# Tail of a fused matmul and rotary kernel: moving part of the last two groups' additions to accumulating DMAs and re-cutting the last group's PSUM units

A Trainium2 kernel in Tile, reviewed for correctness before it was run.

## The reference

~~~python
import numpy as np
def setup_inputs():
    batch, seq, hidden, n_heads = (16, 512, 768, 12)
    head_dim = hidden // n_heads
    return {'x': np.random.randn(batch, seq, hidden).astype(np.float32), 'weight': np.random.randn(hidden, hidden).astype(np.float32), 'cos': np.random.randn(seq, head_dim).astype(np.float32), 'sin': np.random.randn(seq, head_dim).astype(np.float32), 'n_heads': n_heads}
def reference(x: np.ndarray, weight: np.ndarray, cos: np.ndarray, sin: np.ndarray, n_heads: int) -> np.ndarray:
    batch, seq, hidden = x.shape
    head_dim = hidden // n_heads
    y = np.matmul(x, weight)
    y = y.reshape(batch, seq, n_heads, head_dim)
    y1, y2 = (y[..., :head_dim // 2].copy(), y[..., head_dim // 2:].copy())
    cos_exp = cos[np.newaxis, :, np.newaxis, :].copy()
    sin_exp = sin[np.newaxis, :, np.newaxis, :].copy()
    cos1, cos2 = (cos_exp[..., :head_dim // 2].copy(), cos_exp[..., head_dim // 2:].copy())
    sin1, sin2 = (sin_exp[..., :head_dim // 2].copy(), sin_exp[..., head_dim // 2:].copy())
    out1 = y1 * cos1 - y2 * sin1
    out2 = y2 * cos2 + y1 * sin2
    out = np.concatenate([out1, out2], axis=-1)
    return out.reshape(batch, seq, hidden).astype(np.float32)
import numpy as _np_drawn
_drawn = setup_inputs
def setup_inputs():
    _np_drawn.random.seed(54217700)
    return _drawn()
~~~

## The kernel before

This version passed the check below.

~~~python
from contextlib import ExitStack
import numpy as np
import concourse.bass as bass
import concourse.tile as tile
from concourse import mybir
from concourse.bass import ds, ts
from concourse._compat import with_exitstack
FP32 = mybir.dt.float32
FP16 = mybir.dt.float16
MULT = mybir.AluOpType.mult
ADD = mybir.AluOpType.add
class Flow:
    def __init__(self, nc, tc):
        self.nc, self.tc = nc, tc
        self.eng = {
            "pe": nc.tensor, "dve": nc.vector, "act": nc.scalar,
            "pool": nc.gpsimd, "sp": nc.sync,
        }
        self.sems, self.count, self.known = {}, {}, {}
        self.wrote, self.readby = {}, {}
        self.seen = {e: {} for e in self.eng}
    def sem(self, name):
        if name not in self.sems:
            self.sems[name] = self.tc.alloc_semaphore("f_" + name)
            self.count[name] = 0
        return self.sems[name]
    def do(self, e, make, reads=(), writes=(), dma=None, tick=True, after=0):
        need = {}
        for k in reads:
            for s, v in self.wrote.get(k, {}).items():
                need[s] = max(need.get(s, 0), v)
        for k in writes:
            for d in (self.wrote, self.readby):
                for s, v in d.get(k, {}).items():
                    need[s] = max(need.get(s, 0), v)
        if e == "pe":
            need.pop("pe", None)
            if after:
                need["pe"] = after
        waits = self.settle(e, need)
        for s, v in waits[:-1]:
            self.eng[e].wait_ge(self.sem(s), v)
        i = make(self.eng[e])
        if waits:
            s, v = waits[-1]
            i.wait_op(self.sem(s), v, "sem-ge")
        name, step = (dma, 16) if dma else (e, 1)
        self.sem(name)
        at = self.count[name] + step
        if tick or dma:
            i.then_inc(self.sems[name], step)
            self.count[name] = at
            self.known[name, at] = dict(self.seen[e])
        for k in reads:
            d = self.readby.setdefault(k, {})
            d[name] = max(d.get(name, 0), at)
        for k in writes:
            self.wrote[k] = {name: at}
            self.readby[k] = {}
        return i
    def settle(self, e, need):
        seen = self.seen[e]
        left = [(s, v) for s, v in need.items() if seen.get(s, 0) < v]
        out = []
        for s, v in left:
            if any(
                (t, u) != (s, v) and self.known.get((t, u), {}).get(s, 0) >= v
                for t, u in left
            ):
                continue
            out.append((s, v))
        for s, v in left:
            seen[s] = max(seen.get(s, 0), v)
            for t, u in self.known.get((s, v), {}).items():
                seen[t] = max(seen.get(t, 0), u)
        return out
    def finish(self, e, keys):
        need = {}
        for k in keys:
            for d in (self.wrote, self.readby):
                for s, v in d.get(k, {}).items():
                    need[s] = max(need.get(s, 0), v)
        for s, v in self.settle(e, need):
            self.eng[e].wait_ge(self.sem(s), v)
@with_exitstack
def kernel_body(
    ctx: ExitStack,
    tc: tile.TileContext,
    x: bass.AP,
    weight: bass.AP,
    cos: bass.AP,
    sin: bass.AP,
    n_heads: int,
    out: bass.AP,
):
    ctx.enter_context(tc.tile_critical(no_gpsimd_drain=True))
    nc = tc.nc
    f = Flow(nc, tc)
    do = f.do
    P = nc.NUM_PARTITIONS
    B, S, H = x.shape
    NH = int(n_heads)
    D = H // NH
    HD = D // 2
    R = 32
    NQ = P // R
    NT = H // (2 * P)
    SB = S // P
    QB = 4
    NG = B * SB // QB
    NTILE = QB * NG
    CHUNKS = [(t, e) for t in range(NT) for e in range(2)]
    LAST = NG - 1
    BLOCKS = {}
    for g in range(5, 15):
        BLOCKS[g, 1] = "pool" if g % 2 == 0 and g >= 4 else "sp"
    def sbuf(name, shape, dt):
        return nc.alloc_sbuf_tensor(name, shape, dt).ap()
    NX, NB, NBH, NC, NCP, NXT, NXP, NOV = 10, 3, 3, 5, 2, 8, 4, 4
    ident = sbuf("ident", [P, P], FP16)
    cold = sbuf("cold", [P, 512], FP16)
    sin_sb = sbuf("sin_sb", [P, SB, D], FP32)
    csn = sbuf("csn", [P, 2, SB, D], FP32)
    w_raw = sbuf("w_raw", [P, NT, 2, H], FP32)
    w_sb = sbuf("w_sb", [P, NT, 2, H], FP16)
    xs_b = [sbuf(f"xs{i}", [P, H], FP32) for i in range(NX)]
    xb_b = [sbuf(f"xb{i}", [P, 2 * H], FP32) for i in range(NB)]
    xh_b = [sbuf(f"xh{i}", [P, 2 * H], FP16) for i in range(NBH)]
    xc_b = [sbuf(f"xc{i}", [P, H], FP16) for i in range(NC)]
    xd_b = [sbuf(f"xd{i}", [P, 2 * H], FP16) for i in range(NCP)]
    xt_b = [sbuf(f"xt{i}", [P, NT, 2, P], FP16) for i in range(NXT)]
    xp_b = [sbuf(f"xp{i}", [P, 2 * H], FP16) for i in range(NXP)]
    tq_mem = sbuf("tq", [P, 6144], FP32)
    w_flat = w_raw.rearrange("p t e n -> p (t e n)")
    W_HOME = [f"wr{t}{h}" for t, h in CHUNKS]
    def products(at, n, lo, hi):
        mem, base, name = (tq_mem, at, "tq") if at < 6144 else (w_flat, at - 6144, "tw")
        keys = {f"{name}{c // 256}" for j in range(2)
                for c in range(base + j * n + lo, base + j * n + hi, 256)}
        v = mem[:, base : base + 2 * n].rearrange("p (j n) -> p j n", j=2)
        return v[:, :, lo:hi], sorted(keys)
    HOMES0, HOMES, HOMESL = (0, 1024, 3072, 4096), (6144, 0, 3072), (0, 1024, 2048, 3072, 4096, 5120)
    ov_b = [sbuf(f"ov{i}", [P, QB * H], FP32) for i in range(NOV)]
    py = nc.alloc_psum_tensor("py", [P, 6 * 512], FP32).ap()
    pt2 = nc.alloc_psum_tensor("pt", [P, 2, 512], FP32).ap()
    pt_b = [pt2[:, i] for i in range(2)]
    HP = P // 2
    def ring(name, n, state={}):
        k = state.get((id(f), name), 0)
        state[id(f), name] = k + 1
        return k % n
    def copy(e, o, i_):
        return lambda eng: (
            eng.copy(out=o, in_=i_) if e == "act" else eng.tensor_copy(out=o, in_=i_)
        )
    def where(i):
        g, s = divmod(i, QB)
        return QB * (g // SB) + s, g % SB
    def pair_of(i):
        return i // QB, (i % QB) // 2
    def is_block(i):
        return pair_of(i) in BLOCKS
    xs, xc, xT = {}, {}, {}
    def load(i, e="sp"):
        b, r = where(i)
        k = ring("xs", NX)
        xs[i] = k
        do(e, lambda eng: eng.dma_start(
            out=xs_b[k], in_=x[b].rearrange("(p r) h -> r p h", r=SB)[r]),
            writes=[f"xs{k}"], dma=f"xs{k}")
    def load_quarter(gh, q):
        g, h = gh
        b, r = where(g * QB + 2 * h)
        e = BLOCKS[gh]
        src = x[b : b + 2].rearrange("b (j a r) (q k) -> r q a (b j) k", r=SB, a=R, q=NQ)
        if q == 0:
            xs[gh] = ring("xh", NBH) if e == "pool" else ring("xb", NB)
        k = xs[gh]
        name = f"xh{k}" if e == "pool" else f"xb{k}"
        buf = xh_b[k] if e == "pool" else xb_b[k]
        dst = buf.rearrange("p (j k) -> p j k", j=2 * NQ)
        do(e, lambda eng: eng.dma_start(out=dst[ts(q, R)], in_=src[r, q]),
           writes=[f"{name}q{q}"], dma=name)
    wv = weight.rearrange("(p t e) n -> t e p n", t=NT, e=2)
    def load_w(c, e="sp"):
        t, h = c
        do(e, lambda eng: eng.dma_start(out=w_raw[:, t, h], in_=wv[t, h]),
           writes=[f"wr{t}{h}"], dma=f"w{t}{h}")
    def cast_w(c, e):
        t, h = c
        do(e, copy(e, w_sb[:, t, h], w_raw[:, t, h]),
           reads=[f"wr{t}{h}"], writes=[f"w{t}{h}"])
    def cast(i, e):
        k = xs[i]
        c = ring("xc", NC)
        xc[i] = c
        do(e, copy(e, xc_b[c].rearrange("p (t m e) -> p t m e", t=NT, e=2),
                   xs_b[k].rearrange("p (m t e) -> p t m e", t=NT, e=2)),
           reads=[f"xs{k}"], writes=[f"xc{c}"])
    def turn(i, e):
        c = xc[i]
        k = ring("pt", 2)
        z = ring("xt", NXT)
        src = xc_b[c].rearrange("p (t m e) -> p t e m", t=NT, e=2)
        pt = pt_b[k].bitcast(FP16)[:, 0:H].rearrange("p (t e m) -> p t e m", t=NT, e=2)
        for t, h in CHUNKS:
            do("pe", lambda eng: eng.transpose(pt[:, t, h, :], src[:, t, h, :], ident),
               reads=[f"xc{c}", "ident"], writes=[f"pt{k}"], tick=(t, h) == CHUNKS[-1])
        do(e, copy(e, xt_b[z], pt), reads=[f"pt{k}"], writes=[f"xt{z}"])
        xT[i] = (lambda t, h: xt_b[z][:, t, h, :], f"xt{z}")
    def turn_rows(i, e):
        c = xc[i]
        z = ring("xt", NXT)
        src = xc_b[c].rearrange("p (t m e) -> p t e m", t=NT, e=2)
        pts = [pt_b[r].bitcast(FP16)[:, 0 : H // 2].rearrange(
            "p (t e m) -> p t e m", t=NT, e=2) for r in range(2)]
        for t, h in CHUNKS:
            for r in range(2):
                rows = ts(r, HP)
                do("pe", lambda eng: eng.transpose(
                    pts[r][:, t, h, :], src[rows, t, h, :], ident[rows, rows]),
                    reads=[f"xc{c}", "ident"], writes=[f"pt{r}"], tick=(t, h) == CHUNKS[-1])
        do(e, copy(e, xt_b[z].rearrange("p t e (r m) -> p r (t e) m", r=2),
                   pt2.bitcast(FP16)[:, :, 0 : H // 2].rearrange("p r (c m) -> p r c m", m=HP)),
           reads=["pt0", "pt1"], writes=[f"xt{z}"])
        xT[i] = (lambda t, h: xt_b[z][:, t, h, :], f"xt{z}")
    def cast_pair(gh, e="act"):
        k = xs[gh]
        c = ring("xd", NCP)
        xc[gh] = c
        do(e, copy(e, xd_b[c].rearrange("p (t j e) -> p t j e", t=NT, e=2),
                   xb_b[k].rearrange("p (j t e) -> p t j e", t=NT, e=2)),
           reads=[f"xb{k}q{q}" for q in range(NQ)], writes=[f"xd{c}"])
    def turn_pair(gh):
        g, h = gh
        z = ring("xp", NXP)
        dst = xp_b[z].bitcast(FP32)
        if BLOCKS[gh] == "pool":
            k = xs[gh]
            src = xh_b[k].bitcast(FP32).rearrange("p (j t) -> p t j", t=NT)
            rd = [f"xh{k}q{q}" for q in range(NQ)]
        else:
            c = xc[gh]
            src, rd = xd_b[c].bitcast(FP32), [f"xd{c}"]
        v = xp_b[z].rearrange("p (t m e) -> p t e m", t=NT, e=2)
        do("dve", lambda eng: eng.transpose(out=dst, in_=src), reads=rd, writes=[f"xp{z}"])
        for s in (0, 1):
            xT[g * QB + 2 * h + s] = (
                lambda t, e, s=s: v[:, t, e, ts(s, P)], f"xp{z}")
    def units(g):
        if g < LAST:
            cut = [2560] if g == LAST - 1 else []
            at = [0, 512, 1536, 2048] + cut + [3072]
            return [(c, z, py[:, c:z], [f"ps{b}" for b in range(c // 512, z // 512)],
                     "dve" if (g, c) == (LAST - 1, 2560) else "pool")
                    for c, z in zip(at, at[1:])]
        u = [(c, c + 512, py[:, c : c + 512], [f"ps{c // 512}"], "pool")
             for c in range(0, 2048, 512)]
        if g == LAST:
            for k, (home, bank) in enumerate([
                (py[:, 2048:2304], "ps4"), (py[:, 2560:2816], "ps5"),
                (pt_b[0][:, 0:256], "pt0"), (pt_b[1][:, 0:256], "pt1"),
            ]):
                c = 2048 + 256 * k
                u.append((c, c + 256, home, [bank], "pool" if k < 3 else "dve"))
        return u
    def pieces(g, s):
        out_, lo = [], s * H
        for c0, c1, ps, banks, _ in units(g):
            step = 512 if len(banks) > 1 else c1 - c0
            for k, b in enumerate(banks):
                a, z = max(lo, c0 + k * step), min(lo + H, c0 + (k + 1) * step)
                if a < z:
                    out_.append((a, z, ps[:, a - c0 : z - c0], b))
        return out_
    def mm_piece(i, piece, c, start, stop, tick):
        g, s = divmod(i, QB)
        a, z, ps, bank = piece
        get, key = xT[i]
        t, h = c
        do("pe", lambda eng: eng.matmul(
            ps, get(t, h), w_sb[:, t, h, a - s * H : z - s * H], start=start, stop=stop),
            reads=[key, f"w{t}{h}"], writes=[bank], tick=tick)
    LAG = 1024
    closed = {}
    def walk(pair, r):
        g, h = divmod(pair, 2)
        for bank in ((0, 1, 2) if r == 0 else (2, 0, 1)):
            opens = (r == 0) == (bank < 2)
            lo = h * 1536 + bank * 512
            parts = [(lo, lo + 512)] if bank != 1 else [(lo, lo + 256), (lo + 256, lo + 512)]
            for a, z in parts:
                i = g * QB + a // H
                for c in CHUNKS:
                    yield z - a, (g, i, a, z, r, c, opens,
                                  opens and (a, c) == (lo, CHUNKS[0]),
                                  c == CHUNKS[-1], z == lo + 512)
    def one(g, i, a, z, r, c, opens, start, ends, whole):
        s, rows, (t, h), bank = i % QB, ts(r, HP), c, a // 512
        get, key = xT[i]
        after = closed[g, bank] if not opens and c == CHUNKS[0] else 0
        do("pe", lambda eng: eng.matmul(
            py[:, a:z], get(t, h)[rows], w_sb[rows, t, h, a - s * H : z - s * H],
            start=start, stop=not opens and ends and whole, skip_group_check=True),
            reads=[key, f"w{t}{h}"], writes=[f"ps{bank}"], tick=ends, after=after)
        if ends and whole and opens:
            closed[g, bank] = f.count["pe"]
        if ends and whole and not opens:
            ready.setdefault(g, set()).add(bank)
    ready, roped = {}, set()
    lines = [[], []]
    at = [0, LAG]
    def both(upto):
        while True:
            n = [(at[r], r) for r in (0, 1) if lines[r]]
            if not n or min(n)[0] >= upto:
                return
            r = min(n)[1]
            cols, what = lines[r].pop(0)
            at[r] += cols
            one(*what)
            g = what[0]
            for u in units(g):
                k = g, u[0]
                if k not in roped and {b for b in range(u[0] // 512, u[1] // 512)} <= ready.get(g, set()):
                    roped.add(k)
                    rope(g, u)
    ov_of = {}
    late, between, tq_of = [], [], [0]
    def rope(g, u):
        c0, c1, ps, banks, adder = u
        w, r = c1 - c0, g % SB
        nh = w // D
        whole = 0 < g < LAST - 1 and (g, c0 // 1536) != (LAST - 2, 1)
        if adder == "dve" and g == LAST:
            k = len(late)
            tq, keys = xs_b[k][:, 0 : 2 * w].rearrange("p (j n) -> p j n", j=2), [f"xs{k}"]
        elif 0 < g < LAST:
            lo = c0 % 1536
            if lo == 0:
                tq_of[0] = HOMES[ring("tq", len(HOMES))]
            tq, keys = products(tq_of[0], 1536, lo, lo + w)
            if tq_of[0] >= 6144:
                keys = keys + W_HOME
        else:
            homes = HOMESL if g else HOMES0
            tq, keys = products(homes[ring(f"tq{g}", len(homes))], w, 0, w)
        do("dve", lambda eng: eng.tensor_tensor(
            out=tq.rearrange("p j (h d) -> p j h d", d=D),
            in0=ps.rearrange("p (h d) -> p h d", d=D)
            .unsqueeze(1).broadcast_to((P, 2, nh, D)),
            in1=csn[:, :, r, :].unsqueeze(2).broadcast_to((P, 2, nh, D)),
            op=MULT), reads=banks + ["csn"], writes=keys)
        if g not in ov_of:
            ov_of[g] = ring("ov", NOV)
        o = ov_of[g]
        if whole:
            if c0 % 1536 == 0:
                return
            c0, w = c0 - 512, 1536
            tq, keys = products(tq_of[0], 1536, 0, 1536)
        def add():
            do(adder, lambda eng: eng.tensor_tensor(
                out=ov_b[o][:, ds(c0, w)].rearrange("p (h t d) -> p h t d", t=2, d=HD),
                in0=tq[:, 0].rearrange("p (h t d) -> p h t d", t=2, d=HD),
                in1=tq[:, 1].rearrange("p (h t d) -> p h t d", t=2, d=HD)[:, :, ::-1, :],
                op=ADD), reads=[q for q in keys if q not in W_HOME], writes=[f"ov{o}c{c}" for c in range(c0, c1, 64)])
        if adder == "dve":
            (late if g == LAST else between).append(add)
        else:
            add()
        if g == LAST and c0 == 0:
            for more in between:
                more()
    def store(g, c0, c1, e):
        o = ov_of[g]
        b, r = where(g * QB)
        s0, s1 = c0 // H, -(-c1 // H)
        dst = out.rearrange("b (p r) h -> r p b h", r=SB)[r, :, b + s0 : b + s1]
        src = ov_b[o].rearrange("p (b h) -> p b h", b=QB)[:, s0:s1]
        if (c1 - c0) % H:
            dst = dst[:, 0, c0 - s0 * H : c1 - s0 * H]
            src = src[:, 0, c0 - s0 * H : c1 - s0 * H]
        do(e, lambda eng: eng.dma_start(out=dst, in_=src),
           reads=[f"ov{o}c{c}" for c in range(c0, c1, 64)], dma=f"ov{o}_{c0}")
    do("dve", lambda eng: eng.memset(cold, 0.0), writes=["cold"])
    do("pool", lambda eng: eng.memset(ident, 0.0), writes=["ident"])
    do("pool", lambda eng: eng.affine_select(
        out=ident, in_=ident, compare_op=mybir.AluOpType.not_equal, fill=1.0,
        base=0, pattern=[[-1, P]], channel_multiplier=1), writes=["ident"])
    order = [0, 1, "w0", 2, "w1", "w2", 3, "w3", "w4", "w5"]
    for k in order:
        if isinstance(k, int):
            load(k)
        else:
            load_w(CHUNKS[int(k[1])])
    do("sp", lambda eng: eng.dma_start(
        out=csn[:, 0], in_=cos.rearrange("(p r) d -> p r d", r=SB)), writes=["cos"], dma="cos")
    do("sp", lambda eng: eng.dma_start(
        out=sin_sb, in_=sin.rearrange("(p r) d -> p r d", r=SB)), writes=["sin"], dma="sin")
    fetch, quarters = [], []
    soon = [p for p in sorted(BLOCKS) if BLOCKS[p] == "sp"]
    for i in range(QB, NTILE):
        if soon and i >= max(2, soon[0][0] - 1) * QB:
            quarters += [(soon[0], q) for q in (0, 2, 1, 3)]
            soon.pop(0)
        if not is_block(i):
            fetch.append(i)
            if quarters:
                fetch.append(quarters.pop(0))
        elif quarters and quarters[0][0] == pair_of(i):
            fetch.append(quarters.pop(0))
    fetched = [0]
    xs_used, xb_used = [0], [0]
    xs_sent, xb_sent = [4], [0]
    def pump():
        while fetched[0] < len(fetch):
            j = fetch[fetched[0]]
            if isinstance(j, int):
                if xs_sent[0] - xs_used[0] >= NX:
                    return
                load(j)
                xs_sent[0] += 1
            else:
                if j[1] == 0:
                    if xb_sent[0] - xb_used[0] >= NB:
                        return
                    xb_sent[0] += 1
                load_quarter(*j)
            fetched[0] += 1
    WARM = 12
    warmed = [0]
    def warm(k):
        for _ in range(k):
            b = warmed[0] % 6
            do("pe", lambda eng: eng.matmul(
                py[:, ts(b, 512)], cold[:, 0:P], cold, start=True, stop=warmed[0] < WARM - 6),
                reads=["cold"], writes=[f"ps{b}"], tick=False)
            warmed[0] += 1
    def mm0(i, c):
        last = c == CHUNKS[-1]
        ps = pieces(0, i)
        for p in ps:
            a, z, _, bank = p
            stop = last and (z % 512 == 0)
            mm_piece(i, p, c, False, stop, tick=last or p is ps[-1])
    def castx(i, e):
        cast(i, e)
        xs_used[0] += 1
    U0 = units(0)
    warm(9)
    castx(0, "act")
    turn(0, "dve")
    castx(1, "act")
    warm(3)
    turn(1, "dve")
    castx(2, "act")
    cast_w(CHUNKS[0], "dve")
    for i in (0, 1):
        mm0(i, CHUNKS[0])
    turn(2, "act")
    castx(3, "act")
    for c in CHUNKS[1:3]:
        cast_w(c, "dve")
        for i in (0, 1):
            mm0(i, c)
    for c in CHUNKS[:2]:
        mm0(2, c)
    turn(3, "act")
    mm0(2, CHUNKS[2])
    for c in CHUNKS[3:5]:
        cast_w(c, "dve")
        for i in (0, 1, 2):
            mm0(i, c)
    cast_w(CHUNKS[5], "dve")
    do("dve", lambda eng: eng.tensor_copy(
        out=csn[:, 1, :, 0:HD], in_=sin_sb[:, :, HD:D]), reads=["sin"], writes=["csn1"])
    do("dve", lambda eng: eng.tensor_scalar_mul(
        out=csn[:, 1, :, HD:D], in0=sin_sb[:, :, 0:HD], scalar1=-1.0),
        reads=["sin", "csn1", "cos"], writes=["csn"])
    assert not quarters
    pump()
    rows_on = [False]
    state = {"cast": 4, "turn": 4, "bturn": 0, "pool": 0}
    pairs = sorted(BLOCKS)
    pool_pairs = [p for p in pairs if BLOCKS[p] == "pool"]
    def casts(upto, most=NTILE):
        while state["cast"] < min(upto, NTILE) and most > 0:
            most -= 1
            i = state["cast"]
            state["cast"] += 1
            if not is_block(i):
                castx(i, "act")
            elif i % 2 == 0 and BLOCKS[pair_of(i)] == "sp":
                cast_pair(pair_of(i))
                xb_used[0] += 1
            pump()
    def turns(upto, most=NTILE):
        while state["turn"] < min(upto, NTILE) and most > 0:
            i = state["turn"]
            state["turn"] += 1
            if not is_block(i):
                most -= 1
                (turn_rows if rows_on[0] else turn)(i, "act")
    def bturns(upto):
        while state["bturn"] < len(pairs):
            gh = pairs[state["bturn"]]
            if gh[0] * QB + 2 * gh[1] >= upto:
                return
            turn_pair(gh)
            state["bturn"] += 1
    def pool_loads(upto):
        while state["pool"] < len(pool_pairs):
            gh = pool_pairs[state["pool"]]
            if gh[0] * QB + 2 * gh[1] >= upto:
                return
            for q in (0, 2, 1, 3):
                load_quarter(gh, q)
            state["pool"] += 1
    stores = {}
    for g in range(LAST):
        for h in (0, 2):
            i = QB * (g + 1) + h
            q = (g, h * H, (h + 2) * H, "act")
            if g < 3:
                i += g + 1
            elif g < LAST - 4:
                i += QB
            elif g < LAST - 2:
                i = QB * (LAST - 2) + 2 * (g - LAST + 4) + h // 2
            else:
                q = q[:3] + ("sp",)
            stores.setdefault(i, []).append(q)
    C_AHEAD, T_AHEAD, B_AHEAD, P_AHEAD = 5, 3, 4, 20
    ROWS = QB * LAST - 2
    for i in (0, 1):
        mm0(i, CHUNKS[5])
    rope(0, U0[0])
    rope(0, U0[1])
    mm0(2, CHUNKS[5])
    rope(0, U0[2])
    casts(6)
    for c in CHUNKS[:3]:
        mm0(3, c)
    turns(5)
    for c in CHUNKS[3:5]:
        mm0(3, c)
    turns(6)
    mm0(3, CHUNKS[5])
    rope(0, U0[3])
    casts(8)
    for i in range(QB, NTILE):
        g, s = divmod(i, QB)
        us = units(g)
        done_to = (s + 1) * H
        rows_on[0] = QB <= i <= QB * LAST
        if i < ROWS:
            if s % 2 == 0:
                for r in range(2):
                    lines[r].extend(walk(i // 2, r))
            for n in range(1, 4):
                both((i - QB) * 4608 + n * 1536)
                if n == (1 if i > QB else 2):
                    turns(i + T_AHEAD, 1)
        if i == ROWS:
            both(NTILE * 4608)
        for n, p in enumerate(pieces(g, s)) if i >= ROWS else ():
            a, z, _, bank = p
            if n == 1 and i < QB * LAST:
                turns(i + T_AHEAD, 1)
            for c in CHUNKS:
                mm_piece(i, p, c, c == CHUNKS[0], c == CHUNKS[-1],
                         tick=c == CHUNKS[-1])
            for u in us:
                if u[1] == z:
                    rope(g, u)
        bturns(i + B_AHEAD)
        turns(i + 1 + (T_AHEAD if i > QB else 2), 1)
        casts(i + 1 + (C_AHEAD if i > QB else 4), 1 + i % 2)
        pool_loads(i + P_AHEAD)
        for q in stores.get(i, ()):
            store(*q)
        if g == LAST:
            if s == 2:
                store(g, 0, H, "sp")
            if s == 3:
                store(g, H, 2 * H, "act")
    nc.gpsimd.drain()
    store(LAST, 2 * H, 2048, "sp")
    store(LAST, 2048, 3 * H, "act")
    store(LAST, 3 * H, 3 * H + 256, "sp")
    store(LAST, 3 * H + 256, 3 * H + 512, "act")
    for add in late:
        add()
    store(LAST, 3 * H + 512, 4 * H, "sp")
    f.finish("sp", [f"ov{o}c{c}" for o in range(NOV) for c in range(0, QB * H, 64)])
_INS = ['x', 'weight', 'cos', 'sin', 'n_heads']
_OUTS = [((16, 512, 768), 'float32')]
_NUMBERS = {'n_heads': 12}
def kernel(**inputs):
    import numpy as _np
    import concourse.bacc as _bacc
    import concourse.tile as _tile
    from concourse import mybir as _mybir
    from concourse.bass_utils import run_bass_kernel_spmd as _run
    nc = _bacc.Bacc("TRN2", target_bir_lowering=False, num_devices=1)
    arrays, args = {}, []
    for name in _INS:
        if name in _NUMBERS:
            args.append(_NUMBERS[name])
            continue
        a = _np.ascontiguousarray(inputs[name])
        if a.dtype.kind in "iu":
            a = a.astype(_np.int64)
        arrays[f"in_{name}_dram"] = a
        args.append(nc.dram_tensor(f"in_{name}_dram", a.shape, _mybir.dt.from_np(a.dtype), kind="ExternalInput").ap())
    for i, (shape, dtype) in enumerate(_OUTS):
        dt = _mybir.dt.from_np(_np.dtype(dtype))
        args.append(nc.dram_tensor(f"out_{i}_dram", shape, dt, kind="ExternalOutput").ap())
    with _tile.TileContext(nc) as tc:
        kernel_body(tc, *args)
    r = _run(nc, [arrays], core_ids=[0])
    got = tuple(r.results[0][f"out_{i}_dram"] for i in range(len(_OUTS)))
    return got[0]
~~~

## The change

The change shortens the tail by taking the rotary additions of the second half of group 14 and the first half of group 15 off GpSimd's compute path (off VectorE's for columns 2560–3072 of group 14). For those units VectorE writes the cosine product and an already half-swapped sine product. One accumulating DMA then adds the second into the first inside SBUF, and the result is stored straight from the product buffer. The rest of group 15 is cut into six 256-column units over PSUM banks that are free by then, each with its own product home, and the last unit is added on VectorE.

~~~diff
--- before.py
+++ after.py
@@ -138,9 +138,12 @@
         keys = {f"{name}{c // 256}" for j in range(2)
                 for c in range(base + j * n + lo, base + j * n + hi, 256)}
         v = mem[:, base : base + 2 * n].rearrange("p (j n) -> p j n", j=2)
         return v[:, :, lo:hi], sorted(keys)
-    HOMES0, HOMES, HOMESL = (0, 1024, 3072, 4096), (6144, 0, 3072), (0, 1024, 2048, 3072, 4096, 5120)
+    def half(at, lo, n):
+        name, base = ("tq", at + lo) if at < 6144 else ("tw", at - 6144 + lo)
+        return [f"{name}{c // 256}" for c in range(base, base + n, 256)] + (W_HOME if at >= 6144 else [])
+    HOMES0, HOMES, HOMESL = (0, 1024, 3072, 4096), (6144, 0, 3072), tuple(range(3072, 6144, 512))
     ov_b = [sbuf(f"ov{i}", [P, QB * H], FP32) for i in range(NOV)]
     py = nc.alloc_psum_tensor("py", [P, 6 * 512], FP32).ap()
     pt2 = nc.alloc_psum_tensor("pt", [P, 2, 512], FP32).ap()
     pt_b = [pt2[:, i] for i in range(2)]
@@ -251,19 +254,18 @@
         if g < LAST:
             cut = [2560] if g == LAST - 1 else []
             at = [0, 512, 1536, 2048] + cut + [3072]
             return [(c, z, py[:, c:z], [f"ps{b}" for b in range(c // 512, z // 512)],
-                     "dve" if (g, c) == (LAST - 1, 2560) else "pool")
+                     "dma" if g == LAST - 1 and c >= 1536 else "pool")
                     for c, z in zip(at, at[1:])]
-        u = [(c, c + 512, py[:, c : c + 512], [f"ps{c // 512}"], "pool")
-             for c in range(0, 2048, 512)]
-        if g == LAST:
-            for k, (home, bank) in enumerate([
-                (py[:, 2048:2304], "ps4"), (py[:, 2560:2816], "ps5"),
-                (pt_b[0][:, 0:256], "pt0"), (pt_b[1][:, 0:256], "pt1"),
-            ]):
-                c = 2048 + 256 * k
-                u.append((c, c + 256, home, [bank], "pool" if k < 3 else "dve"))
+        u = [(c, c + 512, py[:, c : c + 512], [f"ps{c // 512}"], "dma")
+             for c in range(0, 2 * H, 512)]
+        for k, (home, bank) in enumerate([
+            (py[:, 1536:1792], "ps3"), (py[:, 2048:2304], "ps4"), (py[:, 2560:2816], "ps5"),
+            (pt_b[0][:, 0:256], "pt0"), (pt_b[1][:, 0:256], "pt1"), (py[:, 0:256], "ps0"),
+        ]):
+            c = 2 * H + 256 * k
+            u.append((c, c + 256, home, [bank], "pool" if k < 5 else "dve"))
         return u
     def pieces(g, s):
         out_, lo = [], s * H
         for c0, c1, ps, banks, _ in units(g):
@@ -325,17 +327,16 @@
                 if k not in roped and {b for b in range(u[0] // 512, u[1] // 512)} <= ready.get(g, set()):
                     roped.add(k)
                     rope(g, u)
     ov_of = {}
-    late, between, tq_of = [], [], [0]
+    late, sums, tq_of = [], {}, [0]
     def rope(g, u):
         c0, c1, ps, banks, adder = u
         w, r = c1 - c0, g % SB
         nh = w // D
         whole = 0 < g < LAST - 1 and (g, c0 // 1536) != (LAST - 2, 1)
-        if adder == "dve" and g == LAST:
-            k = len(late)
-            tq, keys = xs_b[k][:, 0 : 2 * w].rearrange("p (j n) -> p j n", j=2), [f"xs{k}"]
+        if g == LAST and adder == "dma":
+            tq, keys = products(0, 1536, c0, c1)
         elif 0 < g < LAST:
             lo = c0 % 1536
             if lo == 0:
                 tq_of[0] = HOMES[ring("tq", len(HOMES))]
@@ -344,14 +345,25 @@
                 keys = keys + W_HOME
         else:
             homes = HOMESL if g else HOMES0
             tq, keys = products(homes[ring(f"tq{g}", len(homes))], w, 0, w)
-        do("dve", lambda eng: eng.tensor_tensor(
-            out=tq.rearrange("p j (h d) -> p j h d", d=D),
-            in0=ps.rearrange("p (h d) -> p h d", d=D)
-            .unsqueeze(1).broadcast_to((P, 2, nh, D)),
-            in1=csn[:, :, r, :].unsqueeze(2).broadcast_to((P, 2, nh, D)),
-            op=MULT), reads=banks + ["csn"], writes=keys)
+        if adder == "dma":
+            for j in range(2):
+                y = ps.rearrange("p (h t d) -> p h t d", t=2, d=HD)
+                m = csn[:, j, r, :].rearrange("p (t d) -> p t d", t=2)
+                if j:
+                    y, m = y[:, :, ::-1, :], m[:, ::-1, :]
+                do("dve", lambda eng: eng.tensor_tensor(
+                    out=tq[:, j].rearrange("p (h t d) -> p h t d", t=2, d=HD), in0=y,
+                    in1=m.unsqueeze(1).broadcast_to((P, nh, 2, HD)), op=MULT),
+                    reads=banks + ["csn"], writes=half(0 if g == LAST else tq_of[0], c0 % 1536 + 1536 * j, w))
+        else:
+            do("dve", lambda eng: eng.tensor_tensor(
+                out=tq.rearrange("p j (h d) -> p j h d", d=D),
+                in0=ps.rearrange("p (h d) -> p h d", d=D)
+                .unsqueeze(1).broadcast_to((P, 2, nh, D)),
+                in1=csn[:, :, r, :].unsqueeze(2).broadcast_to((P, 2, nh, D)),
+                op=MULT), reads=banks + ["csn"], writes=keys)
         if g not in ov_of:
             ov_of[g] = ring("ov", NOV)
         o = ov_of[g]
         if whole:
@@ -364,15 +376,26 @@
                 out=ov_b[o][:, ds(c0, w)].rearrange("p (h t d) -> p h t d", t=2, d=HD),
                 in0=tq[:, 0].rearrange("p (h t d) -> p h t d", t=2, d=HD),
                 in1=tq[:, 1].rearrange("p (h t d) -> p h t d", t=2, d=HD)[:, :, ::-1, :],
                 op=ADD), reads=[q for q in keys if q not in W_HOME], writes=[f"ov{o}c{c}" for c in range(c0, c1, 64)])
-        if adder == "dve":
-            (late if g == LAST else between).append(add)
+        if adder == "dma":
+            if c1 % 1536 == 0:
+                add_by_dma(g)
+        elif adder == "dve":
+            late.append(add)
         else:
             add()
-        if g == LAST and c0 == 0:
-            for more in between:
-                more()
+    def add_by_dma(g):
+        v, keys = products(0 if g == LAST else tq_of[0], 1536, 0, 1536)
+        do("pool", lambda eng: eng.dma_start(out=v[:, 0], in_=v[:, 1], accum_op=ADD),
+           reads=keys, writes=[f"sum{g}"], dma=f"sum{g}")
+        sums[g] = v[:, 0]
+    def store_sum(g, e):
+        c0 = 0 if g == LAST else 2 * H
+        b, r = where(g * QB)
+        dst = out.rearrange("b (p r) h -> r p b h", r=SB)[r, :, b + c0 // H : b + c0 // H + 2]
+        do(e, lambda eng: eng.dma_start(out=dst, in_=sums[g].rearrange("p (b h) -> p b h", b=2)),
+           reads=[f"sum{g}"], dma=f"out{g}_{c0}")
     def store(g, c0, c1, e):
         o = ov_of[g]
         b, r = where(g * QB)
         s0, s1 = c0 // H, -(-c1 // H)
@@ -518,9 +541,9 @@
                 load_quarter(gh, q)
             state["pool"] += 1
     stores = {}
     for g in range(LAST):
-        for h in (0, 2):
+        for h in (0, 2)[: 2 if g < LAST - 1 else 1]:
             i = QB * (g + 1) + h
             q = (g, h * H, (h + 2) * H, "act")
             if g < 3:
                 i += g + 1
@@ -579,22 +602,20 @@
         casts(i + 1 + (C_AHEAD if i > QB else 4), 1 + i % 2)
         pool_loads(i + P_AHEAD)
         for q in stores.get(i, ()):
             store(*q)
-        if g == LAST:
-            if s == 2:
-                store(g, 0, H, "sp")
-            if s == 3:
-                store(g, H, 2 * H, "act")
     nc.gpsimd.drain()
+    store_sum(LAST - 1, "sp")
     store(LAST, 2 * H, 2048, "sp")
     store(LAST, 2048, 3 * H, "act")
+    store_sum(LAST, "act")
     store(LAST, 3 * H, 3 * H + 256, "sp")
     store(LAST, 3 * H + 256, 3 * H + 512, "act")
     for add in late:
         add()
     store(LAST, 3 * H + 512, 4 * H, "sp")
-    f.finish("sp", [f"ov{o}c{c}" for o in range(NOV) for c in range(0, QB * H, 64)])
+    f.finish("sp", [f"ov{o}c{c}" for o in range(NOV) for c in range(0, QB * H, 64)]
+             + [f"sum{g}" for g in sums])
 _INS = ['x', 'weight', 'cos', 'sin', 'n_heads']
 _OUTS = [((16, 512, 768), 'float32')]
 _NUMBERS = {'n_heads': 12}
 def kernel(**inputs):
~~~

## The check

The check is the build for the chip, then a run in the instruction-level simulator with its race detector on. The run must end, and the outputs must be finite and agree with the reference within bounds. The ways it can end:

A. it passes
B. a data race: two accesses to the same memory (SBUF, PSUM or DRAM) that nothing orders, a PSUM bank conflict among them
C. a semaphore race: a wait that different increments can meet, or an increment or clear that is not ordered with a wait and can change what the wait sees
D. deadlock or hang: instructions wait on each other for ever, whether the build finds the cycle, the simulator stops, or the run times out
E. NaN or inf turns up in an output or on the way
F. wrong values: finite, but they differ from the reference by more than the check allows
G. a read of memory that was never written or still holds another tile's data, or an access out of bounds
H. the build refuses the kernel: no space, an operand or instruction that the hardware rules do not allow, or a check of the builder such as low-precision accumulation
I. the chip stops the program with an error

## The review, before the run

**Which units change.** `units(14)` gives "pool" for 0–512 and 512–1536, and "dma" for 1536–2048, 2048–2560 and 2560–3072. `units(15)` gives three "dma" units up to 1536. Six 256-column units follow on ps3, ps4, ps5, pt0, pt1 and ps0 again. `c1 % 1536 == 0` fires once per group among the dma units, at 3072 and at 1536, so `add_by_dma` runs exactly twice.

**Product homes.** `ring("tq", 3)` advances twice per group for g = 1 to 14.
- Group 13's halves take indices 24 and 25, homes 6144 and 0. Group 14's take 26 and 27, homes 3072 and 6144.
- Group 14's DMA half therefore lives in `w_flat[0:3072)`. Group 15's lives in `tq_mem[0:3072)`, last used by group 13's second half.
- `HOMESL` gives six homes of 512 columns in 3072–6144, last used by group 14's first half.
- The three regions are disjoint, and nothing writes the two summed regions afterwards.

**Keys.** `half(at, c0 % 1536 + 1536 * j, w)` yields tw or tq numbers 0–1, 6–7, 2–3, 8–9, 4–5 and 10–11. That is exactly the set `products(at, 1536, 0, 1536)` reads in `add_by_dma`.
- VectorE's rewrite of those keys waits for the earlier pool adds recorded in `readby`.
- `W_HOME` only adds waits.

**The accumulating DMA (least trusted place).** It reads and rewrites `v[:, 0]`, but declares only `reads=keys, writes=[f"sum{g}"]`. That would be unsafe if anything later read the tq/tw keys expecting the sum.
- Before it: GpSimd waits for VectorE's last product on all twelve keys, and both halves are fully written, 3 × 512 columns each.
- After it: the only reader is `store_sum`, which reads `sum{g}` and so waits for the full 16.
- The Trainium skill's DMA page restricts accumulation to the GpSimd queue, which `do("pool", ...)` satisfies. It also warns that nothing protects the destination between the read and the write; no other access overlaps here.
- Source and destination are fp32, disjoint, with 1536 contiguous elements per partition.
- Builder acceptance of `accum_op` rests on this call alone, since no other instruction in the kernel uses it.

**Arithmetic.** `csn[:, 1]` holds [sin2, −sin1]. With both `y` and `m` reversed over t, product 1 is [−y2·sin1, y1·sin2]. Adding [y1·cos1, y2·cos2] gives the reference. The operands have three free dimensions, as before, and only one comes from PSUM. Negative steps were already used in the pool add.

**PSUM.** The last unit reuses ps0 at tile 63. Its first matmul writes key `ps0`, so it waits for the second of the two VectorE reads of columns 0–512, because `readby` keeps the maximum. pt0 and pt1 are written only at tile 63; all transposes are issued by tile 60, and ScalarE's copies are tracked on the same keys. Single-bank pieces slice correctly: tile 62 gets ps3, ps4, ps5 and tile 63 gets pt0, pt1, ps0. Two starts in ps1 occur one after the other, as in the passing version.

**Stores.** `stores` keeps only columns 0–1536 of group 14. `store_sum(14)` writes batches 14 and 15 at r = 2. `store_sum(15)` writes batches 12 and 13 at r = 3. The remaining five stores cover 1536–3072 of group 15. Every output byte is written once.

**Semaphores.** `sum14`, `sum15`, `out14_1536` and `out15_0` are each incremented once by 16 and waited at 16. `finish` includes the sum keys, whose `readby` holds both output DMAs. The total stays far below 256.

**Deadlock.** Dependencies point only to instructions emitted earlier. GpSimd's DMA wait on VectorE precedes its group 15 adds, and those VectorE products do not need those adds.

**Leftovers.** `between` is gone from every use. The `late` add reads tq22 and tq23 with VectorE's own wait. No SBUF was added, and the sum stays fp32.

Chances: A 0.87, B 0.04, C 0.01, D 0.01, E 0.01, F 0.02, G 0.01, H 0.03, I 0.00.

Forecast: A

## The result

The version passed the check. It also gave the right result on a Trainium2 chip.

## Why

Nothing was run with a part left out, so the places below rest on the code, with one simulator pass and a right result on a chip behind them. The slips named were not run.

**The accumulating DMA starts after all its inputs exist.** `add_by_dma` fires on `if c1 % 1536 == 0`, and `do` orders it only behind products already emitted. Emission order therefore matters.
- `ROWS = QB * LAST - 2` is 58, so tiles 58 and 59 take the `pieces` path. Group 14's upper units are then roped as 1536, 2048, 2560.
- Under `walk`, row half 0 closes bank 2 of a pair before row half 1 closes bank 1. Unit 2560 would then have been roped before unit 2048, and the DMA would have summed stale columns.
- Group 15 also takes the `pieces` path, in ascending order.

**The keys match.** `half` names, for three 512-column units and two products, numbers 0–1, 2–3, 4–5 and 6–7, 8–9, 10–11. These are the twelve keys that `products(..., 1536, 0, 1536)` returns as the DMA's reads. Dropping `1536 * j` would have recorded both products under the first six numbers. The DMA would still have waited for both through those keys, but the second product's own keys would have kept an older writer.

**The sum is not stored early.** The DMA declares `writes=[f"sum{g}"]` and `store_sum` declares `reads=[f"sum{g}"]`, so the store waits for the full 16. Had `store_sum` read the product keys, it would have waited only for VectorE and raced with the DMA.

**The sum is not overwritten before its store.** The DMA does not record its write of `v[:, 0]` under the tq or tw keys, so the regions must stay untouched until the store.
- Group 14's sum is in `w_flat[0:1536)`, and the last use of home 6144 is that one.
- Group 15's sum is in `tq_mem[0:1536)`. The new `HOMESL = ... tuple(range(3072, 6144, 512))` keeps the six late units out of it.
- With the old tuple, the units homed at 0 and 1024 would have written over it. VectorE would have waited for the DMA through `readby`, but not for the store, which is emitted later.

**The arithmetic holds because both factors are reversed.** The line `y, m = y[:, :, ::-1, :], m[:, ::-1, :]` gives [−y2·sin1, y1·sin2], which adds directly to [y1·cos1, y2·cos2]. Reversing only `y` would have paired y2 with sin2.

**PSUM reuse is tracked.** The last unit writes `py[:, 0:256]` under key `ps0`. Its first matmul waits for the later of the two VectorE reads of that bank.

**Old stores were removed.** `(0, 2)[: 2 if g < LAST - 1 else 1]` drops group 14's upper store. Kept, it would have sent group 10's leftover columns from the same `ov` buffer to rows that `store_sum` also writes. `finish` gained the sum keys, so the two new stores are waited for.

The evidence does not settle how much time separates these accesses, nor whether the change is faster.

## On a chip

A simulator pass leaves open how a real accumulating DMA behaves beside other traffic: the Trainium skill's "DMA: Bandwidth & Descriptors" says it reads its destination and writes it later with nothing holding the bytes in between. In the code no other access to those bytes falls between the last product and the store, and the result shown on a Trainium2 chip was right; how many chip runs that covers is not shown.

## The review in hindsight

The forecast was right. The deciding step was the paragraph on the accumulating DMA: it saw that the write of `v[:, 0]` is not declared under the product keys, then closed the point with "the only reader is `store_sum`, which reads `sum{g}`" together with the region count that shows nothing writes there afterwards.

One real gap remains. The review says "`add_by_dma` runs exactly twice" and "both halves are fully written", but never checks that the unit ending at 3072 is the last one emitted. `do` sees only earlier emissions, and `walk` finishes bank 5 before bank 4 in an upper half. For group 14 the claim holds because `ROWS` is 58, so tiles 58 and 59 go through `pieces`. That line was in the unchanged code and would have closed the point.

## What to carry to other kernels

When an addition moves to an accumulating DMA, check that every product is emitted before it, that its declared reads equal the producers' keys, and that the store waits on the DMA's own completion. If the in-place write is not recorded under the buffer's usual keys, show by address that nothing else reads or writes the region until the store is done. Where a "last unit" test triggers the DMA, work out the order in which the schedule really emits the units.
